# Adaptive-modulation jobs: column sums of the accumulators moved to a VectorE block transpose and reduce, finished by four small matmuls, with `job_part` placed in the `ex_bc` area

A Trainium2 kernel in raw Bass, reviewed for correctness before it was run.

## The reference

~~~python
import jax, jax.numpy as jnp
from jax import lax
import numpy as np
D_MODEL = 1024
BATCH = 1
SEQ = 128
DEPTH = 2
DEC_BATCH = 1
DEC_SEQ = 512
PAST_LEN = 128
GRID_W = 64
D_SSM = 1024
HEAD_DIM_SSM = 64
N_HEADS_SSM = D_SSM // HEAD_DIM_SSM
N_GROUPS_SSM = 4
D_STATE = 128
D_CONV = 5
SSD_CHUNK = 128
CONV_DIM = D_SSM + 2 * N_GROUPS_SSM * D_STATE
D_GMLP = 1024
N_GROUPS_GMLP = 8
GMLP_GROUP_DIM = D_GMLP // N_GROUPS_GMLP
GMLP_CHUNK = 128
IN_SIZES = (CONV_DIM, D_SSM, 2 * N_HEADS_SSM, D_GMLP, D_GMLP, D_GMLP, D_MODEL, D_MODEL)
D_IN = CONV_DIM + D_SSM + 2 * N_HEADS_SSM + 3 * D_GMLP + 2 * D_MODEL
EPS = 1e-6
kernel_name = 'hybrid_ssd_gmlp_diffusion_step'
def _split_points(sizes):
    pts, acc = [], 0
    for s in sizes[:-1]:
        acc += s
        pts.append(acc)
    return pts
def rms_norm(x, w):
    xf = x.astype(jnp.float32)
    y = xf * lax.rsqrt(jnp.mean(xf * xf, axis=-1, keepdims=True) + EPS)
    return (y * w.astype(jnp.float32)).astype(x.dtype)
def layer_norm(x, w, b):
    xf = x.astype(jnp.float32)
    mu = jnp.mean(xf, axis=-1, keepdims=True)
    xc = xf - mu
    y = xc * lax.rsqrt(jnp.mean(xc * xc, axis=-1, keepdims=True) + EPS)
    return (y * w.astype(jnp.float32) + b.astype(jnp.float32)).astype(x.dtype)
def _dwconv(x, w, b):
    y = lax.conv_general_dilated(x, w[:, None, :], window_strides=(1,), padding='SAME',
                                 dimension_numbers=('NWC', 'WIO', 'NWC'),
                                 feature_group_count=x.shape[-1])
    return y + b
def _grid_to_col_major(t, rows):
    b, l = t.shape[:2]
    rest = t.shape[2:]
    return t.reshape((b, rows, GRID_W) + rest).swapaxes(1, 2).reshape((b, l) + rest)
def _col_major_to_grid(t, rows):
    b, l = t.shape[:2]
    rest = t.shape[2:]
    return t.reshape((b, GRID_W, rows) + rest).swapaxes(1, 2).reshape((b, l) + rest)
def _segsum(a):
    cs = jnp.cumsum(a, axis=-1)
    diff = cs[..., :, None] - cs[..., None, :]
    t = a.shape[-1]
    mask = jnp.tril(jnp.ones((t, t), dtype=bool))
    return jnp.where(mask, diff, -jnp.inf)
def _ssd_scan(x, dt, a, b_mat, c_mat, h0):
    bsz, l, h, p = x.shape
    n = b_mat.shape[-1]
    rep = h // b_mat.shape[2]
    nc = l // SSD_CHUNK
    bh = jnp.repeat(b_mat, rep, axis=2).reshape(bsz, nc, SSD_CHUNK, h, n)
    chh = jnp.repeat(c_mat, rep, axis=2).reshape(bsz, nc, SSD_CHUNK, h, n)
    xc = (x * dt[..., None]).reshape(bsz, nc, SSD_CHUNK, h, p)
    a_dt = (dt * a).reshape(bsz, nc, SSD_CHUNK, h).transpose(0, 3, 1, 2)
    a_cum = jnp.cumsum(a_dt, axis=-1)
    lmat = jnp.exp(_segsum(a_dt))
    y_diag = jnp.einsum('bclhn,bcshn,bhcls,bcshp->bclhp', chh, bh, lmat, xc)
    decay_states = jnp.exp(a_cum[..., -1:] - a_cum)
    states = jnp.einsum('bcshn,bhcs,bcshp->bchpn', bh, decay_states, xc)
    states = jnp.concatenate([h0[:, None], states], axis=1)
    chunk_decay = jnp.exp(_segsum(jnp.pad(a_cum[..., -1], ((0, 0), (0, 0), (1, 0)))))
    new_states = jnp.einsum('bhzc,bchpn->bzhpn', chunk_decay, states)
    states_in, final = new_states[:, :-1], new_states[:, -1]
    y_off = jnp.einsum('bclhn,bchpn,bhcl->bclhp', chh, states_in, jnp.exp(a_cum))
    return (y_diag + y_off).reshape(bsz, l, h, p), final
def _ssd_branch(xbc_raw, dt_raw, z, h0, conv_w, conv_b, dt_bias, a_log, d_skip, ssm_norm_w, rows):
    col_major = rows is not None
    if col_major:
        xbc_raw = _grid_to_col_major(xbc_raw, rows)
        dt_raw = _grid_to_col_major(dt_raw, rows)
    xbc = jax.nn.silu(_dwconv(xbc_raw, conv_w, conv_b))
    bsz, l, _ = xbc.shape
    xs, bm, cm = jnp.split(xbc, [D_SSM, D_SSM + N_GROUPS_SSM * D_STATE], axis=-1)
    f32 = jnp.float32
    xs = xs.reshape(bsz, l, N_HEADS_SSM, HEAD_DIM_SSM).astype(f32)
    bm = bm.reshape(bsz, l, N_GROUPS_SSM, D_STATE).astype(f32)
    cm = cm.reshape(bsz, l, N_GROUPS_SSM, D_STATE).astype(f32)
    dt = jax.nn.softplus(dt_raw.astype(f32).reshape(bsz, l, 2, N_HEADS_SSM) + dt_bias.astype(f32))
    a = -jnp.exp(a_log.astype(f32))
    h0 = h0.astype(f32)
    y_f, h_f = _ssd_scan(xs, dt[:, :, 0], a[0], bm, cm, h0[:, 0])
    y_b, h_b = _ssd_scan(jnp.flip(xs, 1), jnp.flip(dt[:, :, 1], 1), a[1],
                         jnp.flip(bm, 1), jnp.flip(cm, 1), h0[:, 1])
    y = y_f + jnp.flip(y_b, 1) + d_skip.astype(f32)[:, None] * xs
    y = y.reshape(bsz, l, D_SSM).astype(z.dtype)
    if col_major:
        y = _col_major_to_grid(y, rows)
    y = rms_norm(y * jax.nn.silu(z), ssm_norm_w)
    return y, jnp.stack([h_f, h_b], axis=1)
def _gmlp_branch(u_raw, v_raw, z, ln_w, ln_b, w_sp, b_sp):
    u = jax.nn.gelu(u_raw)
    v = layer_norm(jax.nn.gelu(v_raw), ln_w, ln_b)
    bsz, l, _ = v.shape
    vg = v.reshape(bsz, l // GMLP_CHUNK, GMLP_CHUNK, N_GROUPS_GMLP, GMLP_GROUP_DIM)
    s = jnp.einsum('gts,bnsgc->bntgc', w_sp, vg) + b_sp.T[None, None, :, :, None]
    return u * s.reshape(bsz, l, D_GMLP) * jax.nn.silu(z)
def _layer(x, mod, h0, lw, rows):
    (w_in, norm_w, conv_w, conv_b, dt_bias, a_log, d_skip, ssm_norm_w, w_out_m,
     sgu_ln_w, sgu_ln_b, w_sp, b_sp, w_out_g, w_out) = lw
    shift, scale, gate = jnp.split(mod, 3, axis=-1)
    h = rms_norm(x, norm_w) * (1 + scale[:, None]) + shift[:, None]
    proj = h @ w_in
    xbc_raw, z_m, dt_raw, u_raw, v_raw, z_g, gl_m, gl_g = jnp.split(
        proj, _split_points(IN_SIZES), axis=-1)
    y_m, h_fin = _ssd_branch(xbc_raw, dt_raw, z_m, h0, conv_w, conv_b, dt_bias, a_log,
                             d_skip, ssm_norm_w, rows)
    y_g = _gmlp_branch(u_raw, v_raw, z_g, sgu_ln_w, sgu_ln_b, w_sp, b_sp)
    merged = jax.nn.sigmoid(gl_m) * (y_m @ w_out_m) + jax.nn.sigmoid(gl_g) * (y_g @ w_out_g)
    return x + gate[:, None] * (merged @ w_out), h_fin
def setup_inputs(seed: int = 0) -> dict:
    key = jax.random.key(seed)
    ks = jax.random.split(key, 24)
    nrm = jax.random.normal
    f32 = jnp.float32
    dt_lo = CONV_DIM + D_SSM
    dt_hi = dt_lo + 2 * N_HEADS_SSM
    w_in = nrm(ks[5], (DEPTH, D_MODEL, D_IN), f32) * D_MODEL ** -0.5
    w_in = w_in.at[:, :, dt_lo:dt_hi].multiply(0.1)
    dt_init = jnp.exp(jax.random.uniform(ks[8], (DEPTH, 2, N_HEADS_SSM), f32,
                                         np.log(1e-3), np.log(1e-1)))
    dt_bias = dt_init + jnp.log(-jnp.expm1(-dt_init))
    return {
        'x_prompt': nrm(ks[0], (BATCH, SEQ, D_MODEL), f32),
        'x_sample': nrm(ks[1], (DEC_BATCH, DEC_SEQ, D_MODEL), f32),
        'state_ssm': 0.5 * nrm(ks[2], (DEC_BATCH, DEPTH, 2, N_HEADS_SSM, HEAD_DIM_SSM, D_STATE), f32),
        'c': nrm(ks[3], (DEC_BATCH, D_MODEL), f32),
        'c_ctx': nrm(ks[4], (D_MODEL,), f32),
        'w_ada': nrm(ks[6], (DEPTH, D_MODEL, 3 * D_MODEL), f32) * 0.5 * D_MODEL ** -0.5,
        'b_ada': 0.01 * nrm(ks[7], (DEPTH, 3 * D_MODEL), f32),
        'norm_w': 1.0 + 0.1 * nrm(ks[9], (DEPTH, D_MODEL), f32),
        'w_in': w_in,
        'conv_w': nrm(ks[10], (DEPTH, D_CONV, CONV_DIM), f32) * D_CONV ** -0.5,
        'conv_b': 0.01 * nrm(ks[11], (DEPTH, CONV_DIM), f32),
        'dt_bias': dt_bias,
        'a_log': jnp.log(jax.random.uniform(ks[12], (DEPTH, 2, N_HEADS_SSM), f32, 1.0, 16.0)),
        'd_skip': 1.0 + 0.1 * nrm(ks[13], (DEPTH, N_HEADS_SSM), f32),
        'ssm_norm_w': 1.0 + 0.1 * nrm(ks[14], (DEPTH, D_SSM), f32),
        'w_out_m': nrm(ks[15], (DEPTH, D_SSM, D_MODEL), f32) * D_SSM ** -0.5,
        'sgu_ln_w': 1.0 + 0.1 * nrm(ks[16], (DEPTH, D_GMLP), f32),
        'sgu_ln_b': 0.1 * nrm(ks[17], (DEPTH, D_GMLP), f32),
        'w_sp': nrm(ks[18], (DEPTH, N_GROUPS_GMLP, GMLP_CHUNK, GMLP_CHUNK), f32) * GMLP_CHUNK ** -0.5,
        'b_sp': 1.0 + 0.1 * nrm(ks[19], (DEPTH, N_GROUPS_GMLP, GMLP_CHUNK), f32),
        'w_out_g': nrm(ks[20], (DEPTH, D_GMLP, D_MODEL), f32) * D_GMLP ** -0.5,
        'w_out': nrm(ks[21], (DEPTH, D_MODEL, D_MODEL), f32) * D_MODEL ** -0.5,
        'final_norm_w': 1.0 + 0.1 * nrm(ks[22], (D_MODEL,), f32),
    }
def reference(x_prompt, x_sample, state_ssm, c, c_ctx, w_ada, b_ada, norm_w, w_in, conv_w,
              conv_b, dt_bias, a_log, d_skip, ssm_norm_w, w_out_m, sgu_ln_w, sgu_ln_b,
              w_sp, b_sp, w_out_g, w_out, final_norm_w):
    rows = x_sample.shape[1] // GRID_W
    h_ctx = x_prompt
    h_lat = x_sample
    h0_ctx = jnp.zeros((x_prompt.shape[0], 2, N_HEADS_SSM, HEAD_DIM_SSM, D_STATE), jnp.float32)
    silu_c = jax.nn.silu(c)
    silu_cctx = jax.nn.silu(c_ctx)[None, :]
    ctx_states = []
    for i in range(DEPTH):
        lw = (w_in[i], norm_w[i], conv_w[i], conv_b[i], dt_bias[i], a_log[i], d_skip[i],
              ssm_norm_w[i], w_out_m[i], sgu_ln_w[i], sgu_ln_b[i], w_sp[i], b_sp[i],
              w_out_g[i], w_out[i])
        mod_ctx = silu_cctx @ w_ada[i] + b_ada[i]
        mod_lat = silu_c @ w_ada[i] + b_ada[i]
        h_ctx, st = _layer(h_ctx, mod_ctx, h0_ctx, lw, None)
        ctx_states.append(st.astype(x_prompt.dtype))
        h_lat, _ = _layer(h_lat, mod_lat, state_ssm[:, i], lw, rows if i % 2 == 1 else None)
    new_state_ssm = jnp.stack(ctx_states, axis=1)
    y_prompt = rms_norm(h_ctx, final_norm_w)
    y_sample = rms_norm(h_lat, final_norm_w)
    return (y_prompt, y_sample, new_state_ssm)
_drawn_inputs = setup_inputs
def setup_inputs(seed=0):
    import zlib
    import numpy as np
    out = dict(_drawn_inputs(seed))
    spreads = {}
    factors = {'conv_b': 2.886,
     'd_skip': 12.576,
     'sgu_ln_w': 5.518,
     'sgu_ln_b': 4.897,
     'b_sp': 5.325,
     'ssm_norm_w': 2.768}
    for name, (base, spread) in spreads.items():
        noise = np.random.default_rng([zlib.crc32(name.encode()), seed]).standard_normal(out[name].shape)
        drawn = base * np.exp(spread * noise) if base else spread * noise
        out[name] = __import__('jax').numpy.asarray(drawn.astype(out[name].dtype))
    for name, factor in factors.items():
        out[name] = (out[name] * factor).astype(out[name].dtype)
    return out
~~~

## The kernel before

This version passed the check below.

Parts that the change does not touch are left out, as marked.

~~~python
from contextlib import ExitStack
import concourse.bass as bass
from concourse import mybir
P = 128
DEPTH, DM = 2, 1024
KC = DM // P
CTX, LAT = 128, 512
TOK = CTX + LAT
HALF = TOK // 2
GW, GH = 64, LAT // 64
NCH = TOK // P
NH, HD, NG = 16, 64, 4
HPG = NH // NG
GC = HPG * HD
TAPS = 5
PAD = TAPS // 2
CW = CTX + PAD + LAT
LAT0 = CTX + PAD
RAW = CW + 2 * PAD
PITCH = (RAW + 7) // 8 * 8
NCONV = 16
EPS = 1e-6
NT = NCONV + 8 + 16 + 8 + 32 + 8
N_TILES = 1 + NT
LAST = ((0, 3), (3, 5))
LAST_KS = (((0, 3), (3, 5), (5, 8)), ((0, 2), (2, 4), (4, 6), (6, 8)))
V_AT = (3, 4, 9, 10, 15, 16, 22, 23)
CONV_AT = tuple(p for p in range(24) if p not in V_AT)
T_UZ, T_G, T_ZM, T_M, T_OUT = 24, 40, 56, 64, 80
GLM_AT = (T_M, T_M + 1) + tuple(T_M + 2 * j for j in range(2, 8))
OM_AT = (T_M + 2, T_M + 3) + tuple(T_M + 2 * j + 1 for j in range(2, 8))
RAWT = NRAW = 3
DTG = 4
WQ = 4
KS = [k + KC // 2 * half for k in range(KC // 2) for half in (0, 1)]
# ... lines 36 to 53 left out
ACC_USES = accumulator_uses()
# ... lines 55 to 68 left out
ALU = mybir.AluOpType
ACT = mybir.ActivationFunctionType
AXX = mybir.AxisListType.X
A_UNITS = [(c, g) for g in range(NG) for c in range(NCH)]
B_UNITS = [(c, g) for c in range(NCH) for g in range(NG)]
NU = len(A_UNITS)
A_AT = [(18 + a, 2) for a in range(7)] + [(25 + a // 3, 2 + 3 * (a % 3)) for a in range(14)]
X_AT = [(p + 2, 4) for p in CONV_AT[8:14]] + [(24, 3), (24, 6)]
V_BANK = (1, 1, 3, 1)
PBB_AT = (26, 8)
SP_AT = [(29, 4), (30, 4), (31, 4), (33, 4), (35, 4), (37, 4), (38, 6), (39, 6)]
B_AT = [divmod(8 * T_G + 6 * b, 8) for b in range(NU + 2)]
B_AT = [(T_G - 2, 4), (T_G - 1, 8)] + [(p, k + 1) for p, k in B_AT[2:]]
STANDS = sorted([(at, "a", n) for n, at in enumerate(A_AT)] + [(at, "x", n) for n, at in enumerate(X_AT)]
# ... lines 83 to 86 left out
JOBS_FIRST = [(0, q, h) for h in (0, 1) for q in (1, 0)]
NF = len(JOBS_FIRST)
JOBS_LATER = [(0, 2, 0), (0, 2, 1)] + [(1, q, h) for q in (1, 0, 2) for h in (0, 1)]
ADA_AT = [[T_ZM + 3, T_ZM + 5, T_ZM + 7] + [T_M + n for n in range(17)] + [T_OUT + n + 1 for n in range(4)],
          [T_M + n + 1 for n in range(8)]]
ADA_BASE = (0, 24)
JOB_AT = [{T_M + 2: 1, T_M + 6: 2, T_M + 10: 3, T_M + 14: 4, T_OUT + 1: 5, T_OUT + 5: 6}, {T_M + 6: 7, T_M + 10: 8}]
# ... lines 94 to 111 left out
class Chain:
# ... lines 113 to 118 left out
    def wait(self, n=None):
        self.eng.wait_ge(self.sem, self.n if n is None else n)
    def link(self, ins):
        self.mark(ins)
        self.wait()
def build(nc, xT, wts, wada, cT, bada, normw, finalw, ssmw, convw, dtb, alog, dskip, lnw, lnb,
          wsp, bsp, h0, yT, st_out, x_mid, cum_dram):
    ctx = ExitStack()
    mga_dram = nc.dram_tensor("mga_dram", (P, KC, TOK), F32, kind="Internal").ap()
    xf_dram = nc.dram_tensor("xf_dram", (P, KC, TOK), F32, kind="Internal").ap()
    ex_dram = nc.dram_tensor("ex_dram", (DEPTH, NG, 2, HPG, TOK), F32, kind="Internal").ap()
    pos = [1152]
    def region(nbytes):
        at = pos[0]
        pos[0] += (nbytes + 31) // 32 * 32
# ... lines 134 to 137 left out
    def new(name, shape, dt=F32):
        n = 4
        for s in shape[1:]:
            n *= s
        return place(name, shape, region(n), dt)
    ACTB = KC * TOK * 4
    h_hi = new("h_hi", [P, KC, TOK], F32R)
    r_hl = region(ACTB)
    h_lo = place("h_lo", [P, KC, TOK], r_hl, F32R)
    h_pre = place("h_pre", [P, KC, TOK], r_hl)
    w_st = new("w_st", [P, 2, KC * P])
    w_hi = new("w_hi", [P, 2, KC * P], F32R)
    w_lo = new("w_lo", [P, 2, KC * P], F32R)
    r_v = region(ACTB)
    v_tok = place("v_tok", [P, KC, NCH, P], r_v)
    yg_hi = place("yg_hi", [P, KC, TOK], r_v, F32R)
    mg = place("mg", [P, KC, TOK], r_v)
    xf = place("xf", [P, KC, TOK], r_v)
    mh_lo = place("mh_lo", [P, KC, TOK], r_v, F32R)
    r_uz = region(KC * (TOK + 2) * 4)
    p_lo = place("p_lo", [P, KC, TOK + 2], r_uz, F32R)
    uz = place("uz", [P, KC, TOK], r_uz)
    yg_lo = place("yg_lo", [P, KC, TOK], r_uz, F32R)
    mga = place("mga", [P, KC, TOK], r_uz)
    r_r = region(ACTB)
    mh_hi = place("mh_hi", [P, KC, TOK], r_r, F32R)
    r_x = region(ACTB)
    x_tok = place("x_tok", [P, NCH, DM], r_x)
    xr = place("xr", [P, KC, TOK], r_x)
    r_bc = region(8 * CW * 4)
    bc = place("bc", [P, 8, CW], r_bc)
    ym_lo = place("ym_lo", [P, KC, TOK], r_bc, F32R)
    p_hi = place("p_hi", [P, KC, TOK + 2], r_bc, F32R)
    r_t = region(ACTB)
    ym_hi = place("ym_hi", [P, KC, TOK], r_t, F32R)
    raw = place("raw", [P, 2, PITCH], r_t)
# ... lines 174 to 181 left out
    gm = place("gm", [P, 2, 2, P], r_t + 16384)
    yab = place("yab", [P, 2, GC], r_t + 18432)
    scan_tmp = place("scan_tmp", [P, DM], r_t + 4096)
    wsp_sb = place("wsp_sb", [P, 8, P], r_t + 8192)
    pbb = place("pbb", [P, 8, P], r_t + 12288)
    ctx_st = place("ctx_st", [P, 2 * GC], r_t + 18432)
    r_wp = region(8 * DM)
    ada_st = place("ada_st", [P, 2, 2, 512], r_wp)
    ada_pre = place("ada_pre", [P, 4 * NF - 1, 2, 512], r_v)
    r_c = region(5 * TOK * 4)
    c_buf = [place(f"c_buf{i}", [P, TOK], r_c + i * TOK * 4) for i in range(5)]
    dtw = place("dtw", [P, KC, 32], r_c + TOK * 4)
    xw = place("xw", [P, 2, 2, HPG, HD], r_c + 2 * TOK * 4)
    bt = place("bt", [P, 2, P], r_c + 2 * TOK * 4 + 4096)
    dtx = place("dtx", [P, 4, NCH, 32], r_uz)
    cum_bc = [place(f"cum_bc{i}", [P, 2, HPG, P], at) for i, at in enumerate((r_t + 4096, r_c + 2 * TOK * 4))]
    r_a0, r_a1 = region(4096), region(4096)
    ada_row = place("ada_row", [P, 2, 512], r_a1)
    ada_acc = [place(f"ada_acc{i}", [P, 2, 512], at) for i, at in enumerate((r_a0, r_a1))]
    st_at = [r_r + i * 4096 for i in range(5)] + [r_wp, r_wp + 4096, r_a0]
    states = [place(f"states{i}", [P, DM], at) for i, at in enumerate(st_at)]
    tm = place("tm", [P, NCH, 64], r_a1)
    ex = place("ex", [P, 4, NCH, NH], r_a1 + 1280)
    ncf = place("ncf", [P, NCH, NH], r_a1 + 2560)
    ebs = place("ebs", [P, NCH, NH], r_a1 + 2880)
    r_cum = region(TOK * 4)
    cum_t = place("cum_t", [80, TOK], r_cum)
    ex_bc = [place(f"ex_bc{i}", [P, 2, GC], at) for i, at in enumerate((r_cum, region(2 * GC * 4)))]
    ssq = place("ssq", [P, TOK], r_cum)
    tri = new("tri", [P, 2, P])
    maskb = new("maskb", [P, P])
    ident = new("ident", [P, P])
    ones = new("ones", [P, P])
    c_sb = new("c_sb", [P, KC, 2])
    sc = new("sc", [P, 2, KC, 2])
    mods = new("mods", [P, DEPTH * 3, 2, KC])
    amul = new("amul", [P, DEPTH, 2, KC])
    bada_sb = new("bada_sb", [P, DEPTH * 3, KC])
    normw_sb = new("normw_sb", [P, DEPTH, KC])
    finalw_sb = new("finalw_sb", [P, KC])
    ssmw_sb = new("ssmw_sb", [P, DEPTH, KC])
    convw_sb = new("convw_sb", [P, DEPTH, NCONV, TAPS + 1])
    dtb_sb = new("dtb_sb", [P, DEPTH])
    ea = new("ea", [32, DEPTH])
    ea_diag = new("ea_diag", [32, DEPTH, 32])
    ea_bc = new("ea_bc", [P, DEPTH, 32])
    dskip_sb = new("dskip_sb", [P, DEPTH, NH])
    lnw_sb = new("lnw_sb", [P, DEPTH, KC])
    bst = new("bst", [P, NCH, 12])
    mv = new("mv", [P, NCH, 2])
    rv = new("rv", [P, NCH, 1])
    rst = new("rst", [P, 2, NCH])
    eps_sb = new("eps_sb", [P, 1])
    warm = new("warm", [P, 1])
    job_sum = new("job_sum", [P, 2, 4])
    lnb_sb = new("lnb_sb", [P, KC])
    bsh = new("bsh", [P, RAWT + 1, 2])
    sel = new("sel", [P, 32])
    acc = [ctx.enter_context(nc.psum_tensor(f"acc{i}", [P, 2, 512], F32)) for i in range(2)]
    X = [ctx.enter_context(nc.psum_tensor(f"X{i}", [P, 512], F32)) for i in range(4)]
    def sem(name):
        return ctx.enter_context(nc.semaphore(name))
    w_landed = [sem("w_landed0"), sem("w_landed1")]
    w_split, tile_done, w_go = sem("w_split"), sem("tile_done"), sem("w_go")
    acc_free = [sem("acc_free0"), sem("acc_free1")]
    consts_in, consts_made, x_in = sem("consts_in"), sem("consts_made"), sem("x_in")
    norm_in, x_half = sem("norm_in"), sem("x_half")
    x_stored, out_done, wsp_in = sem("x_stored"), sem("out_done"), sem("wsp_in")
    st_in, st_stored = sem("st_in"), sem("st_stored")
    ada_in = [sem("ada_in0"), sem("ada_in1")]
    ada_used, ada_mm = sem("ada_used"), sem("ada_mm")
    pre_in = [sem(f"pre_in{i}") for i in range(2 * NF)]
    row_mm, row_out, job_read = sem("row_mm"), sem("row_out"), sem("job_read")
    c_in, ct_ready, sc_ready = sem("c_in"), sem("ct_ready"), sem("sc_ready")
    sq_ready, sq_used, ssq_ready, stat_ready = sem("sq_ready"), sem("sq_used"), sem("ssq_ready"), sem("stat_ready")
    root_ready, rstd_ready, rbc_ready = sem("root_ready"), sem("rstd_ready"), sem("rbc_ready")
    hpre_ready, hhi_ready, h_ready = sem("hpre_ready"), sem("hhi_ready"), sem("h_ready")
    dte_arg, dte_ready = sem("dte_arg"), sem("dte_ready")
    dtu_ready, dtl_ready = sem("dtu_ready"), sem("dtl_ready")
    ea_ready, diag_ready, ea_mm = sem("ea_ready"), sem("diag_ready"), sem("ea_mm")
    tmT_ready, tm_ready, cum_mm = sem("tmT_ready"), sem("tm_ready"), sem("cum_mm")
    cum_stored, cum_in = sem("cum_stored"), [sem("cum_in0"), sem("cum_in1")]
    cumT_mm, cum_ready, ex_arg, ex_ready = sem("cumT_mm"), sem("cum_ready"), sem("ex_arg"), sem("ex_ready")
    pads_ready, cv_ready, cvt_ready, conv_done = sem("pads_ready"), sem("cv_ready"), sem("cvt_ready"), sem("conv_done")
    tp_ready, tp_out, ln_ready = sem("tp_ready"), sem("tp_out"), sem("ln_ready")
    bt_mm, bt_ready, xw_ready, s_mm, s_out = sem("bt_mm"), sem("bt_ready"), sem("xw_ready"), sem("s_mm"), sem("s_out")
    scan_done, vvar, vroot = sem("scan_done"), sem("vvar"), sem("vroot")
    fbg_ready, t_ready, d_ready, e_ready = sem("fbg_ready"), sem("t_ready"), sem("d_ready"), sem("e_ready")
    gm_ready, gb_ready = sem("gm_ready"), sem("gb_ready")
    m_ready, y_out = sem("m_ready"), sem("y_out")
    zt_ready = sem("zt_ready")
    pbb_mm, pbb_ready, sp_mm, sp_used = sem("pbb_mm"), sem("pbb_ready"), sem("sp_mm"), sem("sp_used")
    ya_ready, yghi_ready, yg_ready = sem("ya_ready"), sem("yghi_ready"), sem("yg_ready")
    y2_ready, ymhi_ready, ym_ready = sem("y2_ready"), sem("ymhi_ready"), sem("ym_ready")
    ry_ready, gt_ready, mg_ready, mhi_ready, mh_ready = sem("ry_ready"), sem("gt_ready"), sem("mg_ready"), sem("mhi_ready"), sem("mh_ready")
    amul_ready, rs_ready = sem("amul_ready"), sem("rs_ready")
    phi_ready, plo_ready, sh_ready = sem("phi_ready"), sem("plo_ready"), sem("sh_ready")
    part_ready, part_out, sum_ready = sem("part_ready"), sem("part_out"), sem("sum_ready")
    dtrow_ready, raw_ready = sem("dtrow_ready"), sem("raw_ready")
    sel_ready, v_made = sem("sel_ready"), sem("v_made")
    dtw_in, dts_ready, dt_done = sem("dtw_in"), sem("dts_ready"), sem("dt_done")
    last_half, last_out = sem("last_half"), sem("last_out")
    exr_ready, ex_stored, ex_in = sem("exr_ready"), sem("ex_stored"), [sem("ex_in0"), sem("ex_in1")]
    xf_stored, xf_in = [sem("xf_stored0"), sem("xf_stored1")], [sem("xf_in0"), sem("xf_in1")]
    fin_ready, mga_in, fw_ready = sem("fin_ready"), sem("mga_in"), sem("fw_ready")
    mga_out = [sem("mga_out0"), sem("mga_out1")]
    s_act, s_dve, s_pool = sem("s_act"), sem("s_dve"), sem("s_pool")
    def ada_first(n):
        return ada_pre[:, n, :, :] if n < 4 * NF - 1 else ada_st[:, 0, :, :]
    def job_rows(n):
        return acc[n][:, 0, :] if n < 2 else X[2][:, :]
    def acc_of(t):
        return acc[ACC_USES[t][0]]
    def f(ap):
        return ap.bitcast(F32)
    def chunk_off(c):
        return 0 if c == 0 else LAT0 + P * (c - 1)
    def xcols(pair, c):
        return pair[1][:, 0:P] if c == 0 else pair[0][:, P * (c - 1):P * c]
    def sq_base(n):
        return 7 * n - max(n - 1, 0) // 2
    def evacuated(eng, t):
        eng.wait_ge(acc_free[ACC_USES[t][0]], ACC_USES[t][1] + 1)
    def raw_buf(p):
# ... lines 306 to 314 left out
    def _(sp):
# ... lines 316 to 324 left out
        def ada(n):
            if n >= 2:
                sp.wait_ge(ada_used, n - 1)
            L, q, hf = JOBS_LATER[n // 4]
            sp.dma_start(ada_st[:, n % 2, :, :], wada[L, q, hf, n % 4, :, :, :]).then_inc(ada_in[n % 2], 16)
# ... lines 330 to 342 left out
        sp.dma_start(ea[:, :], alog).then_inc(norm_in, 16)
        for n in range(4 * NF):
            L, q, hf = JOBS_FIRST[n // 4]
            sp.dma_start(ada_first(n), wada[L, q, hf, n % 4, :, :, :]).then_inc(pre_in[n // 2], 16)
# ... lines 347 to 351 left out
        for t in range(2, DEPTH * NT):
# ... lines 353 to 359 left out
            if p == T_ZM + 1:
                sp.wait_ge(tile_done, L * NT + T_ZM)
                for half in xf_stored:
                    sp.wait_ge(half, 32 * KC // 2 * (L + 1))
                for i, k in enumerate((slice(0, KC // 2), slice(KC // 2, KC))):
                    sp.dma_start(xf[:, k, :], xf_dram[:, k, :]).then_inc(xf_in[i], 16)
            if p == T_ZM + 5:
# ... lines 367 to 385 left out
    def _(pool):
# ... lines 387 to 420 left out
        with pool.Fori(1, DEPTH * NT // 2) as i:
            for slot in range(2):
                split(slot, 16 * i + 16, 2 * i + slot - 1)
                split_hi(slot, 0)
                for q in range(WQ):
                    if q + 1 < WQ:
                        split_hi(slot, q + 1)
                    split_lo(slot, q, 2 * WQ * i + (base + WQ * slot + q + 1))
    @block.tensor
    def _(pe):
        mm = nc.tensor.matmul
        def acc_ready(t):
            at, n = ACC_USES[t]
            if n > 0:
                pe.wait_ge(acc_free[at], n)
        def v_tile(t, half, ready=None, hooks=()):
            j = V_AT.index(t % NT) // 2
            if half == 0:
                acc_ready(t)
                if j > 0:
                    pe.wait_ge(v_made, KC // 2 * (t // NT) + j)
                if j == 3:
                    pe.wait_ge(tp_out, 8 * (t // NT) + 6)
# ... lines 444 to 446 left out
            for i in range(KC // 2):
# ... lines 448 to 452 left out
                for c in range(NCH):
                    out = X[V_BANK[j]][:, 2 * P:4 * P] if c == NCH - 1 else \
                        a[:, c // 2, 2 * P * (c % 2):2 * P * (c % 2 + 1)]
                    for n, (w, x) in enumerate(((w_hi, h_hi), (w_lo, h_hi), (w_hi, h_lo))):
                        last = mm(out.rearrange("p (t n) -> p t n", t=2), x[:, k, P * c:P * (c + 1)],
                                  w[:, s, :].rearrange("p (t k n) -> p k t n", t=2, n=P)[:, i, :, :],
                                  start=(k == 0 and n == 0 and c % 2 == 0),
# ... lines 460 to 465 left out
        def tile(t, hi, lo, ready=None, hooks=(), more=0):
            acc_ready(t)
            for n, k in enumerate(KS):
                last = chunk(t, k, hi, lo, ready, more)
                if n == KC - 1:
# ... lines 471 to 476 left out
        def chunk(t, k, hi, lo, ready=None, more=0):
            a, s, cols = acc_of(t), t % 2, slice(k * P, (k + 1) * P)
            split_in(t, k)
            for n, (w, x) in enumerate(((w_hi, hi), (w_lo, hi), (w_hi, lo))):
                if ready is not None and n != 1:
                    pe.wait_ge(ready[n // 2], 8 * ready[2] + k + 1)
                for hf in range(2):
                    n1 = HALF + hf * more
                    last = mm(a[:, hf, 0:n1], w[:, s, cols], x[:, k, hf * HALF:hf * HALF + n1],
                              start=(k == 0 and n == 0), stop=(k == KC - 1 and n == 2))
            return last
        def dt_part(L, half):
# ... lines 489 to 492 left out
            for hf, at, n, v in ((0, 0, CTX, 0), (0, CTX, HALF - CTX, 1), (1, 0, HALF, 1)):
                for j in range(DTG):
                    k = DTG * half + j
                    mm(a[32 * j:32 * j + 32, hf, at:at + n], dts[:, k, v, :], xr[:, k, hf * HALF + at:hf * HALF + at + n],
                       start=(half == 0 and at == 0), stop=(half == 1 and hf == 0 and at > 0))
        def dt_shift(L):
            a = acc_of(("dt", L))
            for k in range(KC):
                j = k % DTG
                last = mm(a[32 * j:32 * j + 32, 1, HALF:HALF + 2], dtw[:, k, :], mods[:, 3 * L, :, k],
                          start=False, stop=(k >= DTG))
            last.then_inc(dt_done, 1)
        def opening(hi, lo):
            ready = (hhi_ready, h_ready, 0)
            for k in range(KC // 2):
                chunk(0, k, hi, lo, ready)
                if k == 1:
                    first_mm(2)
            first_tp(2)
            first_mm(3)
            first_tp(3)
            dt_part(0, 1)
            pe.wait_ge(job_read, NF)
            dt_shift(0)
            for k in range(KC // 2, KC):
                last = chunk(0, k, hi, lo, ready)
            last.then_inc(tile_done, 1)
        def job_mm(n):
            pe.wait_ge(ada_used, 4 * n)
            pe.wait_ge(job_read, NF + n - 1)
            for v in range(2):
                for j in range(4):
                    last = nc.tensor.transpose(X[2 + v][:, P * j:P * (j + 1)], ada_acc[n % 2][:, v, P * j:P * (j + 1)],
                                               ident[:, :])
            last.then_inc(ada_mm, 1)
        def keep_pace(n):
            for _ in range(n):
                mm(acc[0][:, 1, 0:2 * P], ident[:, :], tri[:, :, :].rearrange("p d n -> p (d n)"), start=True, stop=True)
        def first_mm(n, ks=range(KC)):
            pe.wait_ge(sc_ready, 1)
            at = 4 * n
            if n == 2:
                pe.wait_ge(job_read, 1)
            if n == 3:
                pe.wait_ge(row_out, 3)
            for k in ks:
                j = k % DTG
                if j == 0:
                    pe.wait_ge(pre_in[(at + k // 2) // 2], 32)
                last = mm(job_rows(n)[32 * j:32 * j + 32, :], scp[:, k, :], ada_first(at + k // 2)[:, k % 2, :],
                          start=(k < DTG), stop=(k >= DTG))
            if k == KC - 1:
                last.then_inc(row_mm, 1)
        def first_tp(n):
            pe.wait_ge(row_out, n + 1)
            if n > 1:
                pe.wait_ge(job_read, n)
            for j in range(4):
                last = mm(X[min(2 + n, 3)][:, 0:8].rearrange("p (v j) -> p j v", v=2)[:, j, :],
                          ada_row[:, n % 2, P * j:P * (j + 1)], sel[:, 0:2], start=True, stop=True)
            last.then_inc(ada_mm, 1)
        def stat_mm(n):
            pe.wait_ge(ssq_ready, n + 1)
            for c in range(NCH):
                last = mm(X[0][:, c:c + 1], ssq[:, P * c:P * (c + 1)], ones[:, 0:1], start=True, stop=True)
            last.then_inc(stat_ready, 1)
        def stat_part(n):
            pe.wait_ge(ssq_ready, n + 1)
            for c in range(NCH):
                last = mm(X[0][:, c:c + 1], ssq[:, P * c:P * (c + 1)], ones[:, 0:1], start=True, stop=True)
            last.then_inc(part_ready, 1)
        def stat_last(n):
            pe.wait_ge(part_out, n // 2)
            pe.wait_ge(sq_ready, 8 * n + KC)
            for c in range(NCH):
                last = mm(X[0][:, 8 + c:9 + c], c_buf[3][:, P * c:P * (c + 1)], ones[:, 0:1], start=True, stop=True)
            last.then_inc(stat_ready, 1)
        def last_tile(t, hi, lo):
            acc_ready(t)
            a, s = acc_of(t), t % 2
            for part, (c0, c1) in enumerate(LAST):
                rows = slice(P * c0, P * c1)
                for at, k in enumerate(KS):
                    if part == 0:
                        split_in(t, k)
                    cols = slice(k * P, (k + 1) * P)
                    for n, (w, x) in enumerate(((w_hi, hi), (w_lo, hi), (w_hi, lo))):
                        last = mm(a[:, part, 0:P * (c1 - c0)], w[:, s, cols], x[:, k, rows],
                                  start=(k == 0 and n == 0), stop=(k == KC - 1 and n == 2))
                    if part == 1 and at == 0:
# ... lines 583 to 590 left out
        def last_sums(part):
            pe.wait_ge(part_out, DEPTH)
            pe.wait_ge(sq_ready, 8 * 2 * DEPTH + KC + part)
            for c in range(*LAST[part]):
                last = mm(X[0][:, 8 + c:9 + c], c_buf[3][:, P * c:P * (c + 1)], ones[:, 0:1], start=True, stop=True)
            last.then_inc(stat_ready, 1)
        def last_bc(part):
            pe.wait_ge(rstd_ready, 2 * DEPTH + 1 + part)
            c0, c1 = LAST[part]
            for c in range(c0, c1):
                last = nc.tensor.transpose(X[1 + part][:, P * (c - c0):P * (c - c0 + 1)],
                                           rst[:, 1, c:c + 1].broadcast_to([P, P]), ident[:, :])
            last.then_inc(rbc_ready, 1)
        def stat_bc(n):
            pe.wait_ge(rstd_ready, n + 1)
            for c in range(NCH):
                last = nc.tensor.transpose(xcols((X[0], X[1]), c), rst[:, 1, c:c + 1].broadcast_to([P, P]), ident[:, :])
            last.then_inc(rbc_ready, 1)
        def transposes(src, n):
            if n > 1:
                pe.wait_ge(tp_out, n - 1)
            for c in range(NCH):
                last = nc.tensor.transpose(xcols((X[0], X[1]), c), src(c), ident[:, :])
            last.then_inc(tp_ready, 1)
        def dt_transposes(L):
            pe.wait_ge(dtrow_ready, L + 1)
            for c in range(NCH):
                last = mm(X[2][:, 32 * c:32 * (c + 1)], c_buf[0][:, P * c:P * (c + 1)], sel[:, :],
                          start=True, stop=True)
            if L == 0:
# ... lines 621 to 624 left out
            if L == 0:
                pe.wait_ge(diag_ready, 1)
                mm(X[3][:, 0:32 * DEPTH], ones[0:32, :], ea_diag[:, :, :].rearrange("p l h -> p (l h)"),
                   start=True, stop=True).then_inc(ea_mm, 1)
        def dt_cums2(L):
            pe.wait_ge(tm_ready, L + 1)
# ... lines 631 to 641 left out
        def a_burst(L, a):
            if a > 0:
# ... lines 644 to 649 left out
                if a == 1:
                    pe.wait_ge(v_made, KC // 2 * L + V_BANK.index(3) + 1)
                s = (a - 1) % 2
                cols = slice(0, GC) if c == 1 else slice(GC, 2 * GC) if c == NCH - 1 else slice(0, 2 * GC)
                mm(X[3][:, cols], bt[:, s, :], xw[:, s, :, :, :].rearrange("p d h w -> p (d h w)")[:, cols],
                   start=True, stop=True).then_inc(s_mm, 1)
            if a < NU:
                c, g = A_UNITS[a]
                off = chunk_off(c)
                if a == 0:
                    pe.wait_ge(cum_ready, L + 1)
                nc.tensor.transpose(X[2][:, 0:P], bc[:, g, off:off + P], ident[:, :]).then_inc(bt_mm, 1)
        def b_burst(L, b):
            base = NU * L
# ... lines 664 to 690 left out
            if b < NU:
# ... lines 692 to 697 left out
                mm(X[2][:, 0:P], bc[:, g, off:off + P], bc[:, 4 + g, off:off + P],
                   start=True, stop=True).then_inc(fbg_ready, 1)
        def pbb_products(L):
            pe.wait_ge(wsp_in, 48 * (L + 1))
            pe.wait_ge(tp_out, 8 * (L + 1))
            pe.wait_ge(v_made, KC // 2 * (L + 1))
            for i in range(2):
                last = mm(X[i][:, :], ones[:, :], wsp_sb[:, 4 * i:4 * i + 4, :].rearrange("p g n -> p (g n)"),
# ... lines 706 to 717 left out
        pe.wait_ge(consts_made, 1)
        pe.wait_ge(sel_ready, 1)
        keep_pace(17)
        first_mm(0, range(DTG))
# ... lines 722 to 732 left out
        for L in range(DEPTH):
            T0 = L * NT
            h = (h_hi, h_lo)
            def x_transposes(j):
                pe.wait_ge(conv_done, NCONV * L + 9 + j)
                if X_AT[j][0] > V_AT[-1]:
                    pe.wait_ge(v_made, KC // 2 * (L + 1))
                transposes(lambda c: xo[:, j % 2, chunk_off(c):chunk_off(c) + P], 8 * L + j + 1)
            def stand(what, n):
# ... lines 742 to 792 left out
    def _(act):
        own = Chain(act, s_act)
        A = nc.scalar.activation
# ... lines 796 to 836 left out
        def row_copy(n):
            act.wait_ge(row_mm, n + 1)
            if n >= 2:
                act.wait_ge(ada_mm, n - 1)
            A(ada_row[:, n % 2, :], job_rows(n), ACT.Copy).then_inc(row_out, 1)
        act.wait_ge(x_half, 16)
# ... lines 843 to 850 left out
        for L in range(DEPTH):
# ... lines 852 to 867 left out
            if L == 0:
# ... lines 869 to 874 left out
                row_copy(3)
                act.wait_ge(job_read, NF)
                for k in range(KC // 2, KC):
                    h_high(k)
# ... lines 879 to 946 left out
            for p in range(T_UZ):
# ... lines 948 to 950 left out
                if p in V_AT:
                    j, half = divmod(V_AT.index(p), 2)
                    if half == 1:
# ... lines 954 to 957 left out
                        A(v_tok[:, g, NCH - 1, :], X[V_BANK[j]][:, 2 * P:4 * P].rearrange("p (g n) -> p g n", n=P),
                          ACT.Gelu_apprx_tanh).then_inc(v_made, 1)
                    if L > 0 and p == RAWT + 1:
                        conv_tanh(NRAW - 1)
# ... lines 962 to 990 left out
                if i == 9:
                    act.dma_start(lnb_sb[:, :], lnb[L:L + 1, :].rearrange("l (k p) -> p (l k)", p=P),
                                  allow_slow_non_contiguous=True).then_inc(wsp_in, 16)
                    act.dma_start(states[0][:, :], h0[L, 0, :, :]).then_inc(st_in, 16)
                    act.dma_start(states[2 * (NCH - 2) + 1][:, :], h0[L, 1, :, :]).then_inc(st_in, 16)
# ... lines 996 to 1106 left out
            for j in range(8):
                if L == DEPTH - 1 and j == 7:
                    for part, (c0, c1) in enumerate(LAST):
                        rows = slice(P * c0, P * c1)
                        act.wait_ge(last_out, part + 1)
# ... lines 1112 to 1131 left out
                    final_weight(j, slice(0, TOK))
                if L < DEPTH - 1:
                    act.wait_ge(amul_ready, L + 3)
                    for v, cols in ((0, slice(0, CTX)), (1, slice(CTX, TOK))):
                        last = A(p_hi[:, j, cols], xr[:, j, cols], ACT.Copy, scale=amul[:, L + 1, v, j:j + 1])
                    last.then_inc(phi_ready, 1)
                    if j == 6:
                        act.wait_ge(job_read, 10)
                        A(p_hi[:, :, TOK:TOK + 2], mods[:, 3 * (L + 1), :, :].rearrange("p v k -> p k v"), ACT.Copy)\
                            .then_inc(sh_ready, 1)
            if L < DEPTH - 1:
                act.dma_start(x_mid, xr[:, :, :]).then_inc(x_stored, 16)
    @block.vector
    def _(dve):
        own = Chain(dve, s_dve)
        TT, STT, TS = nc.vector.tensor_tensor, nc.vector.scalar_tensor_tensor, nc.vector.tensor_scalar
        def free(t, ins):
            ins.then_inc(acc_free[ACC_USES[t][0]], 1)
        def per_head(ap, w):
            return ap.unsqueeze(2).broadcast_to([P, ap.shape[1], w])
        def ada(n):
            job, part = n // 4, n % 4
            src = ada_st[:, n % 2, :, :]
            dve.wait_ge(ada_in[n % 2], 16 * ((n - 4) // 2 + 1))
            if part == 0 and job >= 3:
                dve.wait_ge(ada_mm, NF + job - 2)
            if part > 0:
                dve.wait_ge(ada_used, n - 4)
            for kk in range(2):
                k = 2 * part + kk
                for v in range(2):
                    o, w, s = ada_acc[job % 2][:, v, :], src[:, kk, :], sc[:, 1, k, v:v + 1]
                    ins = TS(o, w, s, None, ALU.mult) if k == 0 else \
                        STT(out=o, in0=w, scalar=s, in1=o, op0=ALU.mult, op1=ALU.add)
                    if kk == 1 and v == 1:
                        ins.then_inc(ada_used, 1)
                    else:
                        own.mark(ins)
                if kk == 0:
                    own.wait()
        def job_out(n):
            L, q, hf = (JOBS_FIRST + JOBS_LATER)[n]
            dve.wait_ge(ada_mm, n + 1)
            cols = slice(4 * hf, 4 * hf + 4)
            total = X[min(2 + n, 3)][:, 0:8].rearrange("p (v j) -> p v j", v=2)
            if n >= NF:
                total = job_sum[:, :, :]
                for v in range(2):
                    last = nc.vector.tensor_reduce(total[:, v, :], X[2 + v][:, :].rearrange("p (j n) -> p j n", n=P),
                                                   AXX, ALU.add)
                own.link(last)
            TT(mods[:, 3 * L + q, :, cols], total,
               bada_sb[:, 3 * L + q, cols].unsqueeze(1).broadcast_to([P, 2, 4]), ALU.add).then_inc(job_read, 1)
            dve.wait_ge(job_read, n + 1)
            if q == 1 and (n < NF or hf == 1):
                k0, k1 = (4 * hf, 4 * hf + 4) if n < NF else (0, KC)
                STT(out=amul[:, L, :, k0:k1], in0=mods[:, 3 * L + 1, :, k0:k1], scalar=1.0,
                    in1=normw_sb[:, L, k0:k1].unsqueeze(1).broadcast_to([P, 2, k1 - k0]),
                    op0=ALU.add, op1=ALU.mult).then_inc(amul_ready, 1)
                dve.wait_ge(amul_ready, hf + 1 if n < NF else 3)
        def add_square(n, k):
            dve.wait_ge(sq_ready, 8 * n + k + 1)
            src = c_buf[2 + k % 2][:, :]
            ins = nc.vector.tensor_copy(ssq[:, :], src) if k == 0 else TT(ssq[:, :], ssq[:, :], src, ALU.add)
            if k < KC - (1 if n % 2 or n == 0 else 2):
                ins.then_inc(sq_used, 1)
                dve.wait_ge(sq_used, sq_base(n) + k + 1)
            else:
                ins.then_inc(ssq_ready, 1)
        def rstd(n):
            dve.wait_ge(root_ready, n + 1)
            nc.vector.reciprocal(rst[:, 1, :], rst[:, 0, :]).then_inc(rstd_ready, 1)
        dve.wait_ge(consts_made, 1)
        nc.vector.tensor_reduce(sel[:, :], ident[:, :].rearrange("p (j r) -> p r j", r=32), AXX, ALU.add)\
            .then_inc(sel_ready, 1)
        for at in (32, 64):
            own.mark(nc.vector.memset(dtb_sb[at:2 * at, :], 0.0))
        own.mark(nc.vector.memset(scp[:, :, :], 0.0))
        dve.wait_ge(ct_ready, 1)
        own.link(STT(out=sc[:, 1, :, :], in0=sc[:, 0, :, :], scalar=1.0, in1=c_sb[:, :, :], op0=ALU.add, op1=ALU.mult))
        own.link(TS(sc[:, 1, :, :], sc[:, 1, :, :], 0.5, None, ALU.mult))
        nc.vector.tensor_copy(scp[:, :, 0:2], sc[:, 1, :, :]).then_inc(sc_ready, 1)
        for k in range(KC):
            add_square(0, k)
# ... lines 1216 to 1223 left out
        for L in range(DEPTH):
            T0 = L * NT
            for at in (0, PAD + CTX, RAW - PAD):
                last = nc.vector.memset(raw[:, :, at:at + PAD], 0.0)
            last.then_inc(pads_ready, 1)
            SEG = ((0, slice(0, CTX), X[1][:, 0:CTX]), (1, slice(CTX, TOK), X[0][:, 0:LAT]))
# ... lines 1230 to 1240 left out
            def unscaled(p):
# ... lines 1242 to 1249 left out
                else:
                    nc.vector.tensor_copy(bsh[:, p, :], cols)
                if p == 1:
                    dve.wait_ge(raw_ready, NRAW * (L - 1) + 1)
# ... lines 1254 to 1256 left out
            if L == 0:
                dve.wait_ge(rbc_ready, 1)
                for half in range(2):
                    k0 = KC // 2 * half
                    if half == 1:
                        dve.wait_ge(ea_ready, 1)
                        for d in range(DEPTH):
                            last = TS(ea_diag[:, d, :], ident[0:32, 0:32], ea[:, d:d + 1], None, ALU.mult)
                        last.then_inc(diag_ready, 1)
                        job_out(2)
# ... lines 1267 to 1440 left out
            def y_unit(u):
# ... lines 1442 to 1452 left out
                else:
                    nc.vector.tensor_copy(yf, y).then_inc(y_out, 1)
            def b_unit(b):
                if 1 <= b <= NU:
# ... lines 1457 to 1485 left out
            for what, n in order_dve():
                if what == "a":
                    a_unit(n)
                elif what == "bn":
                    if n == 0:
                        dve.wait_ge(v_made, KC // 2 * (L + 1))
                    for hf in range(2):
                        ins = nc.vector.bn_stats(bst[:, n, 6 * hf:6 * hf + 6], v_tok[:, 4 * hf:4 * hf + 4, n, :])
# ... lines 1494 to 1646 left out
        def last_rstd(part):
# ... lines 1648 to 1650 left out
            dve.wait_ge(root_ready, 2 * DEPTH + 1 + part)
            nc.vector.reciprocal(rst[:, 1, c0:c1], rst[:, 0, c0:c1]).then_inc(rstd_ready, 1)
        def last_scale(part, n):
            (c0, c1), (k0, k1) = LAST[part], LAST_KS[part][n]
# ... lines 1655 to 1675 left out
def kernel(**inputs):
# ... lines 1677 to 1716 left out
    aps = {k: nc.dram_tensor(f"in_{k}", v.shape, F32, kind="ExternalInput").ap() for k, v in ins.items()}
    yT = nc.dram_tensor("yT", (P, KC, TOK), F32, kind="ExternalOutput").ap()
    st = nc.dram_tensor("st", (DEPTH, 2, P, DM), F32, kind="ExternalOutput").ap()
    x_mid = nc.dram_tensor("x_mid", (P, KC, TOK), F32, kind="Internal").ap()
    cum_dram = nc.dram_tensor("cum_dram", (DEPTH, 2 * NH, TOK), F32, kind="Internal").ap()
# ... lines 1722 to 1727 left out
~~~

## The change

Each later modulation job leaves a `[P, 2, 512]` accumulator that must be summed over its 128 partitions and laid out as `[P, 2, 4]`. VectorE now transposes the accumulator in 32×32 blocks into the idle other accumulator and reduces each run of 32 into `job_part`. Four matmuls against `sel` then add the four partition blocks. This replaces eight full PE transposes and two long PSUM reductions per job, frees `X[3]`, and drops `job_sum`.

~~~diff
--- before.py
+++ after.py
@@ -205,9 +205,11 @@
     ncf = place("ncf", [P, NCH, NH], r_a1 + 2560)
     ebs = place("ebs", [P, NCH, NH], r_a1 + 2880)
     r_cum = region(TOK * 4)
     cum_t = place("cum_t", [80, TOK], r_cum)
-    ex_bc = [place(f"ex_bc{i}", [P, 2, GC], at) for i, at in enumerate((r_cum, region(2 * GC * 4)))]
+    r_ex = region(2 * GC * 4)
+    ex_bc = [place(f"ex_bc{i}", [P, 2, GC], at) for i, at in enumerate((r_cum, r_ex))]
+    job_part = place("job_part", [P, 2, 16], r_ex)
     ssq = place("ssq", [P, TOK], r_cum)
     tri = new("tri", [P, 2, P])
     maskb = new("maskb", [P, P])
     ident = new("ident", [P, P])
@@ -232,9 +234,8 @@
     rv = new("rv", [P, NCH, 1])
     rst = new("rst", [P, 2, NCH])
     eps_sb = new("eps_sb", [P, 1])
     warm = new("warm", [P, 1])
-    job_sum = new("job_sum", [P, 2, 4])
     lnb_sb = new("lnb_sb", [P, KC])
     bsh = new("bsh", [P, RAWT + 1, 2])
     sel = new("sel", [P, 32])
     acc = [ctx.enter_context(nc.psum_tensor(f"acc{i}", [P, 2, 512], F32)) for i in range(2)]
@@ -277,9 +278,9 @@
     amul_ready, rs_ready = sem("amul_ready"), sem("rs_ready")
     phi_ready, plo_ready, sh_ready = sem("phi_ready"), sem("plo_ready"), sem("sh_ready")
     part_ready, part_out, sum_ready = sem("part_ready"), sem("part_out"), sem("sum_ready")
     dtrow_ready, raw_ready = sem("dtrow_ready"), sem("raw_ready")
-    sel_ready, v_made = sem("sel_ready"), sem("v_made")
+    sel_ready, v_made, sums_made = sem("sel_ready"), sem("v_made"), sem("sums_made")
     dtw_in, dts_ready, dt_done = sem("dtw_in"), sem("dts_ready"), sem("dt_done")
     last_half, last_out = sem("last_half"), sem("last_out")
     exr_ready, ex_stored, ex_in = sem("exr_ready"), sem("ex_stored"), [sem("ex_in0"), sem("ex_in1")]
     xf_stored, xf_in = [sem("xf_stored0"), sem("xf_stored1")], [sem("xf_in0"), sem("xf_in1")]
@@ -517,14 +518,14 @@
             for k in range(KC // 2, KC):
                 last = chunk(0, k, hi, lo, ready)
             last.then_inc(tile_done, 1)
         def job_mm(n):
-            pe.wait_ge(ada_used, 4 * n)
+            pe.wait_ge(sums_made, n)
             pe.wait_ge(job_read, NF + n - 1)
-            for v in range(2):
-                for j in range(4):
-                    last = nc.tensor.transpose(X[2 + v][:, P * j:P * (j + 1)], ada_acc[n % 2][:, v, P * j:P * (j + 1)],
-                                               ident[:, :])
+            sums = job_part[:, :, :].rearrange("p v (j b) -> p b v j", b=4)
+            for b in range(4):
+                last = mm(X[2][32 * b:32 * b + 32, 0:8].rearrange("p (v j) -> p v j", v=2), sel[:, :], sums[:, b, :, :],
+                          start=True, stop=True)
             last.then_inc(ada_mm, 1)
         def keep_pace(n):
             for _ in range(n):
                 mm(acc[0][:, 1, 0:2 * P], ident[:, :], tri[:, :, :].rearrange("p d n -> p (d n)"), start=True, stop=True)
@@ -1152,10 +1153,8 @@
         def ada(n):
             job, part = n // 4, n % 4
             src = ada_st[:, n % 2, :, :]
             dve.wait_ge(ada_in[n % 2], 16 * ((n - 4) // 2 + 1))
-            if part == 0 and job >= 3:
-                dve.wait_ge(ada_mm, NF + job - 2)
             if part > 0:
                 dve.wait_ge(ada_used, n - 4)
             for kk in range(2):
                 k = 2 * part + kk
@@ -1168,19 +1167,23 @@
                     else:
                         own.mark(ins)
                 if kk == 0:
                     own.wait()
+            if part == 3:
+                column_sums(job)
+        def column_sums(job):
+            dve.wait_ge(ada_used, 4 * job)
+            turned = ada_acc[1 - job % 2][:, :, :].rearrange("p v n -> p (v n)")
+            own.link(nc.vector.transpose(turned, ada_acc[job % 2][:, :, :].rearrange("p v n -> p (v n)")))
+            if job > 1:
+                dve.wait_ge(ada_mm, NF + job - 1)
+            nc.vector.tensor_reduce(job_part[:, :, :], turned.rearrange("p (v b r) -> p v b r", v=2, r=32), AXX, ALU.add)\
+                .then_inc(sums_made, 1)
         def job_out(n):
             L, q, hf = (JOBS_FIRST + JOBS_LATER)[n]
             dve.wait_ge(ada_mm, n + 1)
             cols = slice(4 * hf, 4 * hf + 4)
-            total = X[min(2 + n, 3)][:, 0:8].rearrange("p (v j) -> p v j", v=2)
-            if n >= NF:
-                total = job_sum[:, :, :]
-                for v in range(2):
-                    last = nc.vector.tensor_reduce(total[:, v, :], X[2 + v][:, :].rearrange("p (j n) -> p j n", n=P),
-                                                   AXX, ALU.add)
-                own.link(last)
+            total = X[min(2 + n, 3) if n < NF else 2][:, 0:8].rearrange("p (v j) -> p v j", v=2)
             TT(mods[:, 3 * L + q, :, cols], total,
                bada_sb[:, 3 * L + q, cols].unsqueeze(1).broadcast_to([P, 2, 4]), ALU.add).then_inc(job_read, 1)
             dve.wait_ge(job_read, n + 1)
             if q == 1 and (n < NF or hf == 1):
~~~

## The check

The check is the build for the chip, then a run in the instruction-level simulator with its race detector on. The run must end, and the outputs must be finite and agree with the reference within bounds. The ways it can end:

A. it passes
B. a data race: two accesses to the same memory (SBUF, PSUM or DRAM) that nothing orders, a PSUM bank conflict among them
C. a semaphore race: a wait that different increments can meet, or an increment or clear that is not ordered with a wait and can change what the wait sees
D. deadlock or hang: instructions wait on each other for ever, whether the build finds the cycle, the simulator stops, or the run times out
E. NaN or inf turns up in an output or on the way
F. wrong values: finite, but they differ from the reference by more than the check allows
G. a read of memory that was never written or still holds another tile's data, or an access out of bounds
H. the build refuses the kernel: no space, an operand or instruction that the hardware rules do not allow, or a check of the builder such as low-precision accumulation
I. the chip stops the program with an error

## The review, before the run

**Index algebra.** The block transpose gives `turned[32a+i, 32B+r] = acc[32a+r, 32B+i]`. Reducing over `r` gives `job_part[32a+i, v, B]`, with B from 0 to 15.
- Column n = 128j + 32b + i, so B = 4j + b. This matches `"p v (j b) -> p b v j", b=4`.
- `sel[p, r]` is 1 where p mod 32 = r, so each matmul sums over `a` and writes rows 32b..32b+31.
- `X[2][32b+i, v, j]` is therefore the full column sum, in the layout `job_out` adds to `bada_sb`.
- The shapes agree: stationary `[128, 32]`, moving `[128, 2, 4]`, output `[32, 2, 4]`.

**PSUM.** The four outputs lie in four quadrants of `X[2]`, each with `start=True`. The Trainium skill's PSUM page clears bits per bank and quadrant, and nothing accumulates here. `first_mm` already writes 32-row outputs at the same starts. All 128 partitions of columns 0:8 are written before the read. `job_mm` rewrites them only after `pe.wait_ge(job_read, NF + n - 1)`.

**Counts.**
- Jobs run 1..8. `ada_used` reaches `4 * job` at the fourth part, where `column_sums` waits for it.
- `sums_made` rises once per job, and `job_mm(n)` waits for n.
- `ada_mm` is 4 from `first_tp` plus one per `job_mm`. `NF + job - 1` is therefore exactly the matmuls of job-1, which read `job_part`.
- `job_out` still waits for `ada_mm` of n+1.

**Deadlock.** In layer 0, job j's sums are made at positions 64, 68, 72, 76, 80 and 84. Its matmuls sit at 66, 70, 74, 78, 81 and 85. The wait in job 2 (position 68) needs PE's work at 66, and job 6 (84) needs 81. In layer 1, job 7 at 68 needs layer 0's job 6, and job 8 at 72 needs 70. No wait points forward.

**`ada_acc` reuse.** The transpose of `job` overwrites the accumulator of job-1. That accumulator's only remaining reader, the transpose of job-1, was closed by `own.link`. PE no longer reads `ada_acc`, so removing the `ada_mm` wait from `ada` is consistent.

Part 0 of the next job overwrites `turned` after the `tensor_reduce` that read it. Between jobs 1 and 2 that write-after-read is held only by VectorE's in-order queue. At positions 64 to 65 there may be no wait on `sums_made` or `s_dve` between the two. An earlier instruction's streamed reads precede a later one's writes. The skill's Vector page documents a stale read-after-write, not this direction. This place deserves the least trust.

**Read after write.** The transpose reads both v halves after `ada_used`, which marks only the last write. The earlier write is covered by in-order completion, as it was for PE in the passing version. `own.link` stands between the transpose and the reduce.

**Aliases.**
- `job_part` takes 128 bytes of the 2048 at `r_ex`. `ssq` and `cum_t` fill the separate 2560 bytes at `r_cum`.
- The last B burst is near position 55 and the first write to `job_part` is at 64. The `ex_bc` readers appear to be VectorE's y units, so they come earlier in its own order.
- Layer 1's load of `ex_bc[1]` depends on that layer's cumulative sums. ACT's `job_read, 10` wait already puts those behind job 6.
- `r_a0` is now written at 64 rather than 65, still after the last use of `states[7]`.
- Job 6 writes `r_a1` at 84. Layer 1's `tm` and `ex` come later.

**Build.** Transpose dimensions 128 and 1024 are multiples of 32, and everything is fp32 in SBUF. The reduce input has three free dimensions. Addresses of `r_cum` and `r_ex` are unchanged, and about 135 semaphores are in use. The block transpose is not seen elsewhere in the shown code, so a small builder risk remains.

**Numerics.** The same fp32 terms are summed in a different order.

Chances: A 0.76, B 0.10, C 0.01, D 0.02, E 0.01, F 0.04, G 0.01, H 0.04, I 0.01.

Forecast: A.

## The result

The version failed with a data race.

~~~text
RaceCondition: Single-core race (core 0)
WRITE(ada_acc0_100) without proper synchronization with prior op READ(ada_acc0_100) which is DVE instruction #595, but this WRITE is only synchronized with DVE instructions through #594.
Prior Instruction I-15561 : DVE TensorReduce wait:S[s_dve]>=178 out=[dt.float32@job_part_117_set:[[32, 128], [1, 32]]] in=[dt.float32@ada_acc0_100_set:[[1024, 128], [32, 32], [1, 32]]] op=AluOpType.add axis=AxisListType.X  update:S[sums_made]++1
Current Instruction I-15565 : DVE TensorScalarPtr wait:S[ada_in0]>=48 out=[dt.float32@ada_acc0_100_set:[[1024, 128], [1, 512]]] in=[dt.float32@ada_st_86_set:[[2048, 128], [1, 512]], dt.float32@sc_124_set+16:[[32, 128], [1, 1]]] op0=AluOpType.mult reverse0=False op1=AluOpType.bypass reverse1=False apply_transpose=False is_tensor_scalar_addr=False is_scalar_tensor_tensor=False is_tensor_tensor_scan=False negate_second_output=False  update:S[s_dve]++1
~~~

## The repair

A later version passed the same check. Against the failing version:

~~~diff
--- before.py
+++ after.py
@@ -1148,18 +1148,20 @@
         TT, STT, TS = nc.vector.tensor_tensor, nc.vector.scalar_tensor_tensor, nc.vector.tensor_scalar
         def free(t, ins):
             ins.then_inc(acc_free[ACC_USES[t][0]], 1)
         def per_head(ap, w):
             return ap.unsqueeze(2).broadcast_to([P, ap.shape[1], w])
         def ada(n):
             job, part = n // 4, n % 4
             src = ada_st[:, n % 2, :, :]
             dve.wait_ge(ada_in[n % 2], 16 * ((n - 4) // 2 + 1))
+            if part == 0 and job > 1:
+                dve.wait_ge(sums_made, job - 1)
             if part > 0:
                 dve.wait_ge(ada_used, n - 4)
             for kk in range(2):
                 k = 2 * part + kk
                 for v in range(2):
                     o, w, s = ada_acc[job % 2][:, v, :], src[:, kk, :], sc[:, 1, k, v:v + 1]
                     ins = TS(o, w, s, None, ALU.mult) if k == 0 else \
                         STT(out=o, in0=w, scalar=s, in1=o, op0=ALU.mult, op1=ALU.add)
                     if kk == 1 and v == 1:
~~~

## Why

The fault is a write-after-read on `ada_acc[0]` between two VectorE instructions, with no wait between them that covers the read.

`column_sums` borrows the other accumulator as scratch: `turned = ada_acc[1 - job % 2]`. The next job accumulates into that same buffer, because `ada_acc[job % 2]` for job+1 is `ada_acc[1 - job % 2]` for job. The last reader of `turned` is the `tensor_reduce` into `job_part`. It signals only `.then_inc(sums_made, 1)`, and in the printed code only PE waits on `sums_made`, in `job_mm`.

**Which trip.** The current instruction waits `S[ada_in0]>=48`. The code computes `16 * ((n - 4) // 2 + 1)` on `ada_in[n % 2]`. With n even, 48 gives n = 8, which is job 2, part 0. With v = 0 its output is the first half of `ada_acc[0]`, and `k == 0` makes it the `TS` with `ALU.mult`. The prior instruction reads `ada_acc0` as 32 runs of 32, so it is the reduce of job 1, whose `turned` is `ada_acc[0]`.

**What the write was ordered behind.**
- `own.link` around the block transpose marks `s_dve` and waits for it. The reduce carries that wait as `S[s_dve]>=178`. The transpose is most likely DVE instruction #594 and the reduce is #595.
- The reduce does not mark `s_dve`, so the chain's wait for 178 says nothing of its completion.
- `ada_in0` reaching 48 comes from a DMA that waited on `ada_used`. That semaphore counts finished accumulation parts, not the reduce.
- The `part > 0` wait does not apply at part 0.
- By `ADA_AT` and `JOB_AT`, job 1 ends at position 64, job 2 begins at 65, and job 1's matmuls come at 66. No wait for those matmuls can therefore have covered the reduce on VectorE.

The write is thus synchronized "through #594", one instruction short.

**How the change opened this.** The old guard `if part == 0 and job >= 3:` with `dve.wait_ge(ada_mm, NF + job - 2)` protected the accumulator from PE's transposes of job-2. The change removed that reader along with the guard. It also added a new, later reader of the same buffer, the reduce of job-1, and gave it no guard.

**The repair.** Its two lines are all of it:

`if part == 0 and job > 1:`
`    dve.wait_ge(sums_made, job - 1)`

The reduce of job-1 is the increment that takes `sums_made` to job-1, so the first write of a job now waits for that reduce to complete. Job 1 has no earlier reduce, and later parts follow part 0 through `ada_used`. This is a real order, not a silenced message.

It adds no cycle. The reduce stands earlier in VectorE's order, and its own `ada_mm` wait looks only to the matmuls of the job before it. The later version passed the whole check, so the rest of the change, including the block transpose, the four matmuls, the placement of `job_part` and the dropped `ada_mm` guard, stands as written.

The tool reported one pair. Jobs 3, 4, 5 and 8 show the same pattern in the tables, beginning one position after the earlier job's reduce and before that job's matmuls, but no run reported them.

## On a chip

Nothing shown settles whether a chip would produce a wrong value here. The Trainium skill's Vector page measures stale data for a same-engine read-after-write without a semaphore, while this is the other direction on an in-order queue. The demonstrated harm is the race detector's refusal; overwriting the scratch early on a chip is not run.

## The review in hindsight

The review found the exact pair, named it as the place that "deserves the least trust", and placed it at positions 64 to 65, but it then forecast A.

The step that went wrong is resting the forecast on "An earlier instruction's streamed reads precede a later one's writes." No run shows that sentence false on a chip, but relying on it assumed that VectorE's program order counts as ordering for the check, and answered the doubt with a hardware argument instead of a line of code. It also took as comfort that the Vector page documents a stale read-after-write and not this direction.

The code argued the other way. VectorE waits on its own semaphores throughout: `own.link`, `dve.wait_ge(sq_used, ...)`, `dve.wait_ge(ada_used, n - 4)`. The review itself credited `own.link` with closing the transpose's read of an accumulator. The same test applied to the reduce, which signals only `sums_made`, finds no VectorE wait in the printed code that covers it before the next job's first write.

"removing the `ada_mm` wait from `ada` is consistent" was right as to PE's reads, and the repaired version leaves that wait out; the reader that the change adds, named in the review's next paragraph, needed a wait of its own. The index algebra, the counts and the search for a deadlock agree with the repaired version's pass.

## What to carry to other kernels

When a buffer becomes scratch for another stage, list its new readers before removing the guard that served the old ones. For each reuse, find the wait or explicit drain that covers the last reader ahead of the next write, even when both run on one engine. In this run the detector did not accept VectorE's program order alone. A chain that marks the instruction before the last reader falls one short.
